# A change to a kernel

A Trainium2 kernel in Tile. Each change is traced through the code before it is run; then its result is given, and at the end why.

## The inputs

From the reference program:

~~~python
D_MODEL = 1024
BATCH = 1
SEQ = 1024
DEPTH = 1
HEAD_DIM = 64
HEADS_PER_GROUP = 8
DILATED_GROUPS = ((128, 1), (512, 4), (2048, 16))
N_ATTN_HEADS = HEADS_PER_GROUP * len(DILATED_GROUPS)
ATTN_QKV_WIDTH = N_ATTN_HEADS * HEAD_DIM
ATTN_OUT_WIDTH = HEADS_PER_GROUP * HEAD_DIM
N_FOURIER_GROUPS = 4
FOURIER_GROUP_DIM = 128
FOURIER_WIDTH = N_FOURIER_GROUPS * FOURIER_GROUP_DIM
D_FF = 4 * D_MODEL
NUM_BUCKETS = 32
REL_MAX_DISTANCE = 1024
Q_OFF = 0
K_OFF = Q_OFF + ATTN_QKV_WIDTH
V_OFF = K_OFF + ATTN_QKV_WIDTH
F_OFF = V_OFF + ATTN_QKV_WIDTH
GA_OFF = F_OFF + FOURIER_WIDTH
GF_OFF = GA_OFF + D_MODEL
IN_WIDTH = GF_OFF + D_MODEL
DEEPNORM_ALPHA = (2 * DEPTH) ** 0.25
DEEPNORM_BETA = (8 * DEPTH) ** -0.25
LN_EPS = 1e-5
NEG_INF = -1e30
kernel_name = "hybrid_fourier_dilated_attn_encoder"
_drawn_inputs = setup_inputs
def setup_inputs(seed: int = 0) -> dict:
    key = jax.random.key(seed)
    ks = jax.random.split(key, 16)
    f32 = jnp.float32
    nrm = lambda k, shape, scale: jax.random.normal(k, shape, f32) * scale
    return {
        "x": nrm(ks[0], (BATCH, SEQ, D_MODEL), 1.0),
        "rel_bias": nrm(ks[1], (NUM_BUCKETS, N_ATTN_HEADS), 0.1),
        "w_in": nrm(ks[2], (DEPTH, D_MODEL, IN_WIDTH), D_MODEL ** -0.5),
        "w_fourier_out": nrm(ks[3], (DEPTH, FOURIER_WIDTH, D_MODEL), DEEPNORM_BETA * FOURIER_WIDTH ** -0.5),
        "w_attn_out": nrm(ks[4], (DEPTH, ATTN_OUT_WIDTH, D_MODEL), DEEPNORM_BETA * ATTN_OUT_WIDTH ** -0.5),
        "w_out": nrm(ks[5], (DEPTH, D_MODEL, D_MODEL), DEEPNORM_BETA * D_MODEL ** -0.5),
        "ln1_g": 1.0 + nrm(ks[6], (DEPTH, D_MODEL), 0.02),
        "ln1_b": nrm(ks[7], (DEPTH, D_MODEL), 0.02),
        "w_up": nrm(ks[8], (DEPTH, D_MODEL, D_FF), D_MODEL ** -0.5),
        "b_up": nrm(ks[9], (DEPTH, D_FF), 0.02),
        "w_down": nrm(ks[10], (DEPTH, D_FF, D_MODEL), DEEPNORM_BETA * D_FF ** -0.5),
        "b_down": nrm(ks[11], (DEPTH, D_MODEL), 0.02),
        "ln2_g": 1.0 + nrm(ks[12], (DEPTH, D_MODEL), 0.02),
        "ln2_b": nrm(ks[13], (DEPTH, D_MODEL), 0.02),
    }
def setup_inputs(seed=0):
    import zlib
    import numpy as np
    out = dict(_drawn_inputs(seed))
    spreads = {}
    factors = {'rel_bias': 8.0,
     'w_attn_out': 3.436,
     'ln1_b': 2.766,
     'b_up': 4.658,
     'b_down': 3.946,
     'ln2_g': 2.889,
     'ln2_b': 2.747}
    for name, (base, spread) in spreads.items():
        noise = np.random.default_rng([zlib.crc32(name.encode()), seed]).standard_normal(out[name].shape)
        drawn = base * np.exp(spread * noise) if base else spread * noise
        out[name] = __import__('jax').numpy.asarray(drawn.astype(out[name].dtype))
    for name, factor in factors.items():
        out[name] = (out[name] * factor).astype(out[name].dtype)
    return out
~~~

## The kernel

This version passes the check below. Parts that the changes do not touch are left out, as marked.

~~~python
import math
from contextlib import ExitStack
import numpy as np
import concourse.bass as bass
import concourse.tile as tile
from concourse import mybir
from concourse.masks import make_identity
from concourse._compat import with_exitstack
F32 = mybir.dt.float32
F32R = mybir.dt.float32r
AF = mybir.ActivationFunctionType
ALU = mybir.AluOpType
D = 1024
NEG = -1e30
ALPHA = 2 ** 0.25
EPS = 1e-5
QK_SCALE = 0.125
NE = 1024
E_OFF = (0, 384, 768)
PB = {"mm": 3, "s": 2, "pt": 2, "o": 1}
BANKS = ("mm", "mm", "mm", "s", "s", "pt", "pt", "o")
@with_exitstack
def tile_hybrid_layer(ctx, tc, a, out):
    nc = tc.nc
    const = ctx.enter_context(tc.tile_pool(name="const", bufs=1))
    ring = ctx.enter_context(tc.tile_pool(name="ring", bufs=1))
    dram = ctx.enter_context(tc.tile_pool(name="dram", bufs=1, space=bass.MemoryType.DRAM))
    psum = ctx.enter_context(tc.tile_pool(name="psum", bufs=1, space=bass.MemoryType.PSUM))
    serial = [0]
    def nm(s):
        serial[0] += 1
        return f"{s}_{serial[0]}"
    def T(tag, bufs, cols):
        def make(shape, dt=F32, name=tag):
            assert math.prod(shape[1:]) <= cols, (tag, shape)
            return ring.tile(shape, dt, tag=tag, bufs=bufs, name=nm(name))
        return make
    U = T("U", 31, 1032)
    wr = T("wr", 3, 1028)
    wh = T("wh", 5, 1024)
    wl = T("wl", 5, 1024)
    half = T("S", 8, 512)
    tmp = T("PT", 6, 514)
    def ps(tag):
        return psum.tile([128, 512], F32, tag=tag, bufs=PB[tag], name=nm("p" + tag))
    def split(src, h, l):
        nc.scalar.copy(h, src)
        nc.vector.tensor_tensor(l, src, h.bitcast(F32), op=ALU.subtract)
    def weights(src, shape):
        r = wr(shape)
        nc.sync.dma_start(r, src)
        h, l = wh(shape, F32R), wl(shape, F32R)
        split(r, h, l)
        return h, l
    def mm3(o, lh, ll, rh, rl, first, last):
        nc.tensor.matmul(o, lh, rh, start=first, stop=False)
        nc.tensor.matmul(o, lh, rl, start=False, stop=False)
        nc.tensor.matmul(o, ll, rh, start=False, stop=last)
    zero = const.tile([128, 1], F32, name="zero")
    nc.vector.memset(zero, 0.0)
    eps = const.tile([128, 1], F32, name="eps")
    nc.vector.memset(eps, EPS)
    warm = const.tile([128, 1], F32, name="warm")
    nc.scalar.copy(warm, zero)
    ident = const.tile([128, 128], F32, name="ident")
    make_identity(nc, ident)
    xh, xl = [], []
    def v_cols(g, t):
        if g == 0:
            return slice(64 + 128 * t, 192 + 128 * t)
        if g == 1:
            r, b = divmod(t, 2)
            return slice(512 * b + r, 512 * b + r + 509, 4)
        return slice(t, t + 1017, 8)
    def v_lhs(g, t, k):
        if g == 0 and t == 7:
            return xeh[:, k, :], xel[:, k, :]
        c = v_cols(g, t)
        return xh[k][:, c], xl[k][:, c]
    def v_alloc():
        return [U([128, 2, 512], name="v") for _ in range(4)]
    V = {0: v_alloc()}
    xTk = a["xT"].rearrange("(k p) n -> p k n", p=128)
    accs = [ps(t) for t in BANKS]
    vw = {}
    for k in range(8):
        x = wr([128, 1024])
        xh.append(U([128, 1024], F32R, "xh"))
        xl.append(U([128, 1024], F32R, "xl"))
        if k == 0:
            w0 = tmp([128, 512]), tmp([128, 512])
            for c in range(2):
                s = slice(512 * c, 512 * c + 512)
                nc.sync.dma_start(x[:, s], a["xT"][0:128, s])
                nc.sync.dma_start(w0[c], a["wv"][0, 0, :, c])
                split(x[:, s], xh[0][:, s], xl[0][:, s])
                vw[c] = tmp([128, 512], F32R), tmp([128, 512], F32R)
                split(w0[c], *vw[c])
            xeh, xel = U([128, 8, 128], F32R, "xe"), U([128, 8, 128], F32R, "xe")
            xer = wr([128, 8, 128])
            nc.sync.dma_start(xer[:, :, 0:64], xTk[:, :, 960:1024])
            nc.sync.dma_start(xer[:, :, 64:128], xTk[:, :, 0:64])
            split(xer, xeh, xel)
        else:
            nc.sync.dma_start(x, a["xT"][128 * k:128 * k + 128])
            split(x, xh[k], xl[k])
            if k % 2 == 0:
                w = weights(a["wv"][0, k // 2], [128, 2, 512])
                for c in range(2):
                    vw[k + c] = w[0][:, c], w[1][:, c]
        for t in range(8):
            mm3(accs[t], *v_lhs(0, t, k), *vw[k], k == 0, k == 7)
    for t in range(8):
        (nc.vector.tensor_copy if t % 2 else nc.scalar.copy)(V[0][t // 2][:, t % 2], accs[t])
    def values(g):
        V[g] = v_alloc()
        w = [weights(a["wv"][g, u], [128, 2, 512]) for u in range(4)]
        for t in range(8):
            p = ps("mm")
            for k in range(8):
                mm3(p, *v_lhs(g, t, k), w[k // 2][0][:, k % 2], w[k // 2][1][:, k % 2], k == 0, k == 7)
            (nc.vector.tensor_copy if t % 2 else nc.scalar.copy)(V[g][t // 2][:, t % 2], p)
    bd = dram.tile([24, NE], F32, name="bd")
    chan = const.tile([128, 129], F32, name="chan")
    def bias_rows():
        nc.sync.dma_start(chan, a["chan"])
        rb = const.tile([33, 24], F32, name="rb")
        nc.vector.memset(rb[32:33], NEG)
        nc.sync.dma_start(rb[0:32], a["rel_bias"])
        e = wr([33, NE])
        nc.sync.dma_start(e, a["onehot"])
        rows = U([24, NE])
        for c in range(2):
            p = ps("pt")
            nc.tensor.matmul(p[0:24], rb, e[:, 512 * c:512 * c + 512], start=True, stop=True)
            nc.vector.tensor_copy(rows[:, 512 * c:512 * c + 512], p[0:24])
        nc.sync.dma_start(bd, rows)
    def bias_tile(g, hp):
        n = 128 if g == 2 else 256
        b = tmp([128, 2, 256], name="bias")
        for hh in range(2):
            off = bd.offset + (8 * g + 2 * hp + hh) * NE + E_OFF[g]
            nc.sync.dma_start(b[:, hh, :n], bass.AP(tensor=bd.tensor, offset=off, ap=[[1, 128], [1, n]]))
        return b
    od = dram.tile([3, 4, 128, 1024], F32, name="od")
    sd = dram.tile([3, 4, 4, 1024], F32, name="sd")
    def project(g, hp):
        qk = []
        for i in range(2):
            w = weights(a["wqk"][g, hp, i], [128, 8, 128])
            t = U([128, 1024], name="qk")
            for c in range(2):
                p = ps("mm")
                for k in range(8):
                    mm3(p, w[0][:, k], w[1][:, k], xh[k][:, 512 * c:512 * c + 512],
                        xl[k][:, 512 * c:512 * c + 512], k == 0, k == 7)
                if g == 0:
                    o, v = t[:, 512 * c:512 * c + 512], p
                elif g == 1:
                    o = t.rearrange("p (r j) -> p r j", r=4)[:, :, 128 * c:128 * c + 128]
                    v = p.rearrange("p (j r) -> p r j", r=4)
                else:
                    o = t.rearrange("p (a n) -> p a n", a=8)[:, :, 64 * c:64 * c + 64]
                    v = p.rearrange("p (n a) -> p a n", a=8)
                if i == 0:
                    nc.scalar.mul(o, v, QK_SCALE)
                else:
                    nc.scalar.copy(o, v)
# ... lines 169 to 183 left out
    def attention(g, hp, q, k, bias):
        st = const.tile([128, 2, 2, 8], F32, tag="st", bufs=2, name=nm("st"))
# ... lines 186 to 209 left out
        acc = {}
# ... lines 211 to 214 left out
                p = ps("pt")
# ... lines 216 to 269 left out
        p = ps("pt")
# ... lines 271 to 273 left out
        for kh in range(4):
# ... lines 275 to 282 left out
            else:
                nc.scalar.dma_start(dst.rearrange("(q a n) -> a q n", q=4, a=8),
                                    rows.rearrange("a (q n) -> a q n", q=4))
    def proj_half(w, c, tag="mm"):
        p = ps(tag)
        for k in range(8):
            mm3(p, w[0][:, k], w[1][:, k], xh[k][:, 512 * c:512 * c + 512], xl[k][:, 512 * c:512 * c + 512],
                k == 0, k == 7)
        return p
    def gates(name, d, make):
        w = weights(a[name][d], [128, 8, 128])
        g = []
        for c in range(2):
            p = proj_half(w, c)
            s = make([128, 512], name="gate")
            nc.scalar.activation(s, p, AF.Sigmoid)
            g.append(s)
        return g
    def fourier_weights(dh):
        wa, wb, we = (wr([128, 2, 512]) for _ in range(3))
# ... lines 303 to 306 left out
        nc.vector.tensor_tensor(we, wa, wb, op=ALU.add)
        nc.vector.tensor_tensor(wb, wa, wb, op=ALU.subtract)
        w4 = {}
        for key, src in (("e", we), ("o", wb)):
# ... lines 311 to 319 left out
    todo = [(g, hp) for g in range(3) for hp in range(4)]
    cur = project(0, 0)
    bias_rows()
    for i, (g, hp) in enumerate(todo):
        bias = bias_tile(g, hp)
# ... lines 325 to 332 left out
    ad = dram.tile([3, 8, 1024], F32, name="ad")
# ... lines 334 to 342 left out
        def token(t, g):
            return t.rearrange("p (r j) -> p j r", r=(1, 4, 8)[g])
        def group(t, g):
            return t.rearrange("p (j r) -> p j r", r=(1, 4, 8)[g])
# ... lines 347 to 392 left out
            p = ps(("pt", "s")[d % 2])
# ... lines 394 to 401 left out
    mid = ps("mm")
# ... lines 403 to 411 left out
    def table(name, i, n):
        r = wr([128, 2, n])
        nc.sync.dma_start(r, a[name][i])
        h, l = U([128, 2, n], F32R, name), U([128, 2, n], F32R, name)
        nc.scalar.copy(h, r)
        nc.gpsimd.tensor_tensor(l, r, h.bitcast(F32), op=ALU.subtract)
        tables[name].append((h, l))
    accs = [ps(t) for t in ("s", "s", "pt", "pt", "o", "mm", "mm", "mm")]
    for k in range(8):
# ... lines 421 to 431 left out
        for t in range(4):
            s = slice(128 * t, 128 * t + 128)
            mm3(accs[t][:, :260], eh[:, 0, s], el[:, 0, s], ch[:, :260], cl[:, :260], k == 0, k == 7)
        for t in range(4):
            s = slice(128 * t, 128 * t + 128)
            mm3(accs[4 + t][:, :256], eh[:, 1, s], el[:, 1, s], ch[:, 260:], cl[:, 260:], k == 0, k == 7)
        if k % 2:
            table(*(("cos", 0, 514), ("cos", 1, 514), ("sin", 0, 512), ("sin", 1, 512))[k // 2])
# ... lines 440 to 442 left out
    a4h = const.tile([128, 4, 4], F32R, name="a4h")
    a4l = const.tile([128, 4, 4], F32R, name="a4l")
    for t in range(4):
        split(accs[t][:, 4:260], abh[t // 2][:, t % 2, 0:256], abl[t // 2][:, t % 2, 0:256])
        split(accs[t][:, 0:4], a4h[:, t], a4l[:, t])
    for t in range(4):
        split(accs[4 + t][:, :256], abh[t // 2][:, t % 2, 256:512], abl[t // 2][:, t % 2, 256:512])
    CC = ((0, 258), (258, 514))
    pth, ptl = U([128, 2, 514], F32R, "pth"), U([128, 2, 514], F32R, "ptl")
    qth, qtl = U([128, 2, 512], F32R, "qth"), U([128, 2, 512], F32R, "qtl")
    p4 = tmp([128, 514], F32R, "p4")
    nc.vector.tensor_copy(p4, zero.to_broadcast([128, 514]))
    for m in range(3):
        M = 4 if m == 2 else 128
        for ci, (c0, c1) in enumerate(CC):
            p = ps(("mm", "s")[ci])[:M, :c1 - c0]
            for t in range(4):
                ms = slice(0, 4) if m == 2 else slice(4 + 128 * m, 132 + 128 * m)
                if m == 2:
                    lh, ll = a4h[:, t], a4l[:, t]
                else:
                    lh, ll = (v[t // 2][:, t % 2, 128 * m:128 * m + 128] for v in (abh, abl))
                mm3(p, lh, ll, cosh[t // 2][:, t % 2, c0:c1], cosl[t // 2][:, t % 2, c0:c1], t == 0, False)
            nc.tensor.matmul(p, mh5[:, ms], alt[:, c0:c1], start=False, stop=False)
            nc.tensor.matmul(p, ml5[:, ms], alt[:, c0:c1], start=False, stop=True)
            if m < 2:
                split(p, pth[:, m, c0:c1], ptl[:, m, c0:c1])
            else:
                nc.scalar.copy(p4[0:4, c0:c1], p)
                nc.scalar.copy(p4[64:68, c0:c1], p)
                nc.vector.tensor_tensor(p4[32:36, c0:c1], p, p4[0:4, c0:c1].bitcast(F32), op=ALU.subtract)
    for m in range(2):
        p = ps("pt")
        for t in range(4):
            lh, ll = (v[t // 2][:, t % 2, 256 + 128 * m:384 + 128 * m] for v in (abh, abl))
            mm3(p, lh, ll, sinh[t // 2][:, t % 2], sinl[t // 2][:, t % 2], t == 0, t == 3)
        split(p, qth[:, m], qtl[:, m])
    merged = []
    for d in range(8):
        if d == 1:
            group_weights()
        gate = gates("wgf", d, tmp) if d else gate_f0
        if d == 3:
            w4n = fourier_weights(1)
        if d % 4 == 0:
            w4, ws = w4n
        dc = slice(128 * (d % 4), 128 * (d % 4) + 128)
        yp = []
        for c0, c1 in CC:
            p = ps("s")[:, :c1 - c0]
            for m in range(2):
                mm3(p, w4["e"][0][:, m, dc], w4["e"][1][:, m, dc], pth[:, m, c0:c1], ptl[:, m, c0:c1], m == 0, False)
            nc.tensor.matmul(p, ws[0:68, dc], p4[0:68, c0:c1], start=False, stop=True)
            yp.append(p)
        p = ps("pt")
        for m in range(2):
            mm3(p, w4["o"][0][:, m, dc], w4["o"][1][:, m, dc], qth[:, m], qtl[:, m], m == 0, m == 1)
        yq = tmp([128, 512])
        nc.scalar.copy(yq, p)
        y = U([128, 1024], name="mg")
        nc.vector.tensor_tensor(y[:, 0:258], yp[0], yq[:, 0:258], op=ALU.subtract)
        nc.vector.tensor_tensor(y[:, 258:512], yp[1][:, 0:254], yq[:, 258:512], op=ALU.subtract)
        nc.vector.tensor_copy(y[:, 512:513], yp[1][:, 254:255])
        nc.vector.tensor_tensor(y[:, 1023:766:-1], yp[0][:, 1:258], yq[:, 1:258], op=ALU.add)
        nc.vector.tensor_tensor(y[:, 766:512:-1], yp[1][:, 0:254], yq[:, 258:512], op=ALU.add)
        for c in range(2):
            s = slice(512 * c, 512 * c + 512)
            nc.vector.tensor_tensor(y[:, s], y[:, s], gate[c], op=ALU.mult)
        merged.append(y)
        if d in (1, 3, 5):
            combine(d // 2)
    gate_a0 = gates("wga", 0, tmp)
    combine(3)
    def attn_out(d, gate):
        dc = slice(128 * (d % 2), 128 * (d % 2) + 128)
        for c in range(2):
            s = slice(512 * c, 512 * c + 512)
            p = ps("s")
            for hp in range(4):
                mm3(p, wo[0][:, hp, dc], wo[1][:, hp, dc], ath[hp][:, s], atl[hp, c], hp == 0, hp == 3)
            nc.vector.tensor_tensor(gate[c], gate[c], p, op=ALU.mult)
            nc.vector.tensor_tensor(merged[d][:, s], merged[d][:, s], gate[c], op=ALU.add)
    prev = None
    for d in range(8):
        g = gates("wga", d, tmp) if d else gate_a0
        if d:
            attn_out(d - 1, prev)
        if d % 2 == 0:
            wo = weights(a["wao"][d // 2], [128, 4, 256])
        prev = g
    attn_out(7, prev)
    mgh, mgl = {}, {}
    for c in range(2):
        for d in range(8):
            if d % 2 == 0:
                mgh[c, d // 2] = U([128, 2, 512], F32R, "mgh")
                mgl[c, d // 2] = U([128, 2, 512], F32R, "mgl")
            split(merged[d][:, 512 * c:512 * c + 512], mgh[c, d // 2][:, d % 2], mgl[c, d // 2][:, d % 2])
    def row(name):
        t = U([128, 1024], name=name)
        src = a[name]
        nc.sync.dma_start(t, bass.AP(tensor=src.tensor, offset=src.offset, ap=[[0, 128], [1, 1024]]))
        return t
    def norm_stats(z, halves=(0, 1), st=None):
        if st is None:
            st = const.tile([128, 2, 6], F32, tag="lnst", bufs=2, name=nm("lnst"))
        for i in halves:
            nc.vector.bn_stats(st[:, i], z[:, 512 * i:512 * i + 512])
        return st
    def norm_scale(st, also=None):
        q = const.tile([128, 6], F32, tag="lnq", bufs=2, name=nm("lnq"))
        nc.vector.bn_aggr(q[:, 0:2], st)
        v, r, t = q[:, 1:2], q[:, 2:3], q[:, 3:4]
        nc.scalar.activation(r, v, AF.Sqrt, bias=eps)
        nc.vector.tensor_scalar(q[:, 4:5], v, EPS, None, op0=ALU.add)
        v = q[:, 4:5]
        nc.vector.reciprocal(r, r)
        nc.vector.scalar_tensor_tensor(t, r, r, v, op0=ALU.mult, op1=ALU.mult)
        nc.vector.tensor_scalar(t, t, -0.5, 1.5, op0=ALU.mult, op1=ALU.add)
        nc.vector.tensor_tensor(r, r, t, op=ALU.mult)
        if also is None:
            return q[:, 0:1], r
        nc.vector.tensor_scalar(q[:, 5:6], r, also, None, op0=ALU.mult)
        return q[:, 0:1], r, q[:, 5:6]
    g1, b1, bdn = row("ln1_g"), row("ln1_b"), row("b_down")
    nc.vector.scalar_tensor_tensor(bdn, b1, ALPHA, bdn, op0=ALU.mult, op1=ALU.add)
    bup = const.tile([128, 32], F32, name="bup")
    nc.sync.dma_start(bup, a["b_up"])
    wup = {}
    acc = []
    h1h, h1l = {}, {}
    late = []
    def transposed(hf, t, h):
        tc_ = slice(128 * t, 128 * t + 128)
        for q in range(2):
            p = ps("s")
            for i in range(4):
                k = 4 * q + i
                nc.tensor.transpose(p[:, 128 * i:128 * i + 128], h[:, 128 * k:128 * k + 128], ident)
            for i in range(2):
                dp = 2 * q + i
                if t == 0:
                    h1h[hf, dp] = U([128, 2, 512], F32R, "h1h")
                    h1l[hf, dp] = U([128, 2, 512], F32R, "h1l")
                split(p[:, 256 * i:256 * i + 256].rearrange("p (d n) -> p d n", d=2),
                      h1h[hf, dp][:, :, tc_], h1l[hf, dp][:, :, tc_])
    for hf in range(2):
        zs = [U([128, 1024], name="z") for _ in range(4)]
        for c in range(2):
            s = slice(512 * c, 512 * c + 512)
            w = [weights(a["wout"][c, u], [128, 2, 512]) for u in range(4)]
            if hf and c:
                wup[0] = weights(a["wup"][0], [128, 8, 128])
            for t in range(4):
                p = ps("mm")
                tc_ = slice(128 * t, 128 * t + 128)
                xr = tmp([128, 512])
                nc.sync.dma_start(xr, a["xr"][512 * hf + 128 * t:512 * hf + 128 * t + 128, s])
                for k in range(8):
                    mm3(p, mgh[hf, k // 2][:, k % 2, tc_], mgl[hf, k // 2][:, k % 2, tc_],
                        w[k // 2][0][:, k % 2], w[k // 2][1][:, k % 2], k == 0, k == 7)
                if len(late) > 1 or late and c == 0:
                    transposed(*late.pop(0))
                nc.vector.scalar_tensor_tensor(zs[t][:, s], xr, ALPHA, p, op0=ALU.mult, op1=ALU.add)
                if hf and c and t == 3:
                    wup[1] = weights(a["wup"][1], [128, 8, 128])
                if c == 1:
                    h = U([128, 1024], name="h1")
                    mu, r, ra = norm_scale(norm_stats(zs[t]), ALPHA)
                    nc.vector.scalar_tensor_tensor(h, zs[t], mu, g1, op0=ALU.subtract, op1=ALU.mult)
                    ac = zs[t]
                    nc.scalar.mul(ac, h, ra)
                    if t < 3:
                        nc.scalar.mul(h, h, r)
                        nc.gpsimd.tensor_tensor(h, h, b1, op=ALU.add)
                    else:
                        nc.vector.scalar_tensor_tensor(h, h, r, b1, op0=ALU.mult, op1=ALU.add)
                    nc.gpsimd.tensor_tensor(ac, ac, bdn, op=ALU.add)
                    acc.append(ac)
                    late.append((hf, t, h))
    hid = {}
    def up(fs):
        w = {f: wup[f] if f in wup else weights(a["wup"][f], [128, 8, 128]) for f in fs}
        for f in fs:
            hid[f] = U([128, 1024], F32R, "hid"), []
        for c in range(2):
            while c and late:
                transposed(*late.pop(0))
            for f in fs:
                p = ps("mm")
                for k in range(8):
                    mm3(p, w[f][0][:, k], w[f][1][:, k], h1h[c, k // 2][:, k % 2], h1l[c, k // 2][:, k % 2],
                        k == 0, k == 7)
                r, q = tmp([128, 512]), tmp([128, 512])
                nc.scalar.activation(r, p, AF.Relu, bias=bup[:, f:f + 1])
                nc.vector.tensor_tensor(q, r, r, op=ALU.mult)
                l = half([128, 512], F32R, "hidl")
                split(q, hid[f][0][:, 512 * c:512 * c + 512], l)
                hid[f][1].append(l)
    def down(fs, after):
        w = [weights(a["wdn"][f], [128, 1024]) for f in fs]
        for t in range(8):
            for c in range(2):
                s = slice(512 * c, 512 * c + 512)
                p = ps(("s", "pt")[c])
                for i, f in enumerate(fs):
                    hh, ls = hid[f]
                    mm3(p, hh[:, 128 * t:128 * t + 128], ls[t // 4][:, 128 * (t % 4):128 * (t % 4) + 128],
                        w[i][0][:, s], w[i][1][:, s], i == 0, i == len(fs) - 1)
                nc.vector.tensor_tensor(acc[t][:, s], acc[t][:, s], p, op=ALU.add)
            after(t)
    groups = [range(f, f + 2) for f in range(0, 28, 2)] + [range(28, 32)]
    up(groups[0])
    for i, fs in enumerate(groups):
        if i + 1 < len(groups):
            for f in groups[i + 1][::2]:
                up((f, f + 1))
            down(fs, lambda t: None)
        else:
            g2, b2 = row("ln2_g"), row("ln2_b")
            def finish(t):
                z = acc[t]
                mu, r = norm_scale(norm_stats(z))
                for c in range(2):
                    s = slice(512 * c, 512 * c + 512)
                    nc.vector.scalar_tensor_tensor(z[:, s], z[:, s], mu, g2[:, s], op0=ALU.subtract, op1=ALU.mult)
                    if t < 7:
                        nc.scalar.mul(z[:, s], z[:, s], r)
                        nc.gpsimd.tensor_tensor(z[:, s], z[:, s], b2[:, s], op=ALU.add)
                    else:
                        nc.vector.scalar_tensor_tensor(z[:, s], z[:, s], r, b2[:, s], op0=ALU.mult, op1=ALU.add)
                    nc.sync.dma_start(out[128 * t:128 * t + 128, s], z[:, s])
            down(fs, finish)
def onehot():
    half_ = 16
    def bucket(rel):
        rel = np.asarray(rel)
        ret = np.where(rel > 0, half_, 0)
        n = np.abs(rel)
        f = np.maximum(n, 1).astype(np.float32)
        large = 8 + (np.log(f / 8) / math.log(1024 / 8) * (half_ - 8)).astype(np.int32)
        return (ret + np.where(n < 8, n, np.minimum(large, half_ - 1))).astype(np.int32)
    e = np.zeros((33, NE), np.float32)
    for g, dil in ((0, 1), (1, 4)):
        for i in range(384):
            dd = 191 - i
            e[bucket(dd * dil) if abs(dd) <= 64 else 32, E_OFF[g] + i] = 1
    for i in range(256):
        dd = 127 - i
        e[32 if dd % 2 else bucket(dd // 2 * 16), E_OFF[2] + i] = 1
    return e
def layouts(x, rel_bias, w_in, w_fourier_out, w_attn_out, w_out, ln1_g, ln1_b, w_up, b_up, w_down, b_down, ln2_g, ln2_b):
    c = lambda v: np.ascontiguousarray(v, dtype=np.float32)
    wi = np.asarray(w_in[0])
    a = {}
# ... lines 698 to 710 left out
    a["w64"] = c(w4[:, :, 64].transpose(2, 0, 1, 3).reshape(2, 4, 512))
    n = np.arange(512)[:, None]
    k = np.arange(514)[None, :]
    ang = 2 * np.pi * ((n * k) % 1024) / 1024
    cos = np.cos(ang) * (k < 513)
    a["cos"] = c(cos.reshape(2, 2, 128, 514).transpose(0, 2, 1, 3))
    a["sin"] = c(np.sin(ang[:, :512]).reshape(2, 2, 128, 512).transpose(0, 2, 1, 3))
    a["alt"] = c(np.where(k < 513, 1 - 2 * (k % 2), 0))
    ch = np.arange(128)[:, None]
    ac = 2 * np.pi * ((ch * np.arange(65)[None]) % 128) / 128
    a["chan"] = c(np.concatenate([np.cos(ac[:, 64:65]), np.cos(ac[:, :64]),
                                  np.sin(ac[:, :64])], 1) / math.sqrt(1024 * 128))
    a["wao"] = c(np.asarray(w_attn_out[0]).reshape(4, 128, 4, 256).transpose(2, 1, 0, 3))
    a["wout"] = c(np.asarray(w_out[0]).reshape(4, 2, 128, 2, 512).transpose(3, 0, 2, 1, 4))
    a["wup"] = c(np.asarray(w_up[0]).reshape(8, 128, 32, 128).transpose(2, 1, 0, 3))
    a["wdn"] = c(np.asarray(w_down[0]).reshape(32, 128, 1024))
    a["b_up"] = c(np.asarray(b_up[0]).reshape(32, 128).T)
    for name, v in (("ln1_g", ln1_g), ("ln1_b", ln1_b), ("b_down", b_down), ("ln2_g", ln2_g), ("ln2_b", ln2_b)):
        a[name] = c(v[0])
    return a
def kernel(**inputs):
    import concourse.bacc as _bacc
    import concourse.tile as _tile
    from concourse import mybir as _mybir
    from concourse.bass_utils import run_bass_kernel_spmd as _run
    nc = _bacc.Bacc("TRN2", target_bir_lowering=False, num_devices=1)
    arrays, aps = {}, {}
    for name, v in layouts(**inputs).items():
        arrays[f"in_{name}_dram"] = v
        aps[name] = nc.dram_tensor(f"in_{name}_dram", v.shape, _mybir.dt.from_np(v.dtype), kind="ExternalInput").ap()
    out = nc.dram_tensor("out_0_dram", (1024, 1024), F32, kind="ExternalOutput").ap()
    with _tile.TileContext(nc) as tc:
        tile_hybrid_layer(tc, aps, out)
    r = _run(nc, [arrays], core_ids=[0])
    return r.results[0]["out_0_dram"].reshape(1, 1024, 1024)
~~~

## The check

Each version is built for the chip and then run in the instruction-level simulator with its race detector on. The run must end, and the outputs must be finite and agree with the reference within bounds. A version can fail by a data race, a semaphore race, a deadlock, NaN or inf, wrong values, a read of memory that it has not written, or a refusal by the build. The simulator fills memory that was never written with NaN and refuses most reads of bytes that still belong to an earlier tile. Tile gives a tile its slot at its first write; tiles of one tag take their slots in the order in which the code first writes them, while other ready work may be reordered; a deadlock over slots is found when the kernel is built.

## Change 1, to the kernel above

~~~diff
--- before.py
+++ after.py
@@ -23,22 +23,22 @@
 def tile_hybrid_layer(ctx, tc, a, out):
     nc = tc.nc
     const = ctx.enter_context(tc.tile_pool(name="const", bufs=1))
-    ring = ctx.enter_context(tc.tile_pool(name="ring", bufs=1))
+    ring_scope = tc.tile_pool(name="ring", bufs=1)
+    pools = {"ring": ring_scope.__enter__()}
     dram = ctx.enter_context(tc.tile_pool(name="dram", bufs=1, space=bass.MemoryType.DRAM))
     psum = ctx.enter_context(tc.tile_pool(name="psum", bufs=1, space=bass.MemoryType.PSUM))
     serial = [0]
     def nm(s):
         serial[0] += 1
         return f"{s}_{serial[0]}"
-    def T(tag, bufs, cols):
+    def T(tag, bufs, cols, pool="ring"):
         def make(shape, dt=F32, name=tag):
             assert math.prod(shape[1:]) <= cols, (tag, shape)
-            return ring.tile(shape, dt, tag=tag, bufs=bufs, name=nm(name))
+            return pools[pool].tile(shape, dt, tag=tag, bufs=bufs, name=nm(name))
         return make
     U = T("U", 31, 1032)
     wr = T("wr", 3, 1028)
-    wh = T("wh", 5, 1024)
-    wl = T("wl", 5, 1024)
+    wh = wl = T("w", 10, 1024)
     half = T("S", 8, 512)
     tmp = T("PT", 6, 514)
     def ps(tag):
@@ -52,10 +52,10 @@
         h, l = wh(shape, F32R), wl(shape, F32R)
         split(r, h, l)
         return h, l
-    def mm3(o, lh, ll, rh, rl, first, last):
-        nc.tensor.matmul(o, lh, rh, start=first, stop=False)
-        nc.tensor.matmul(o, lh, rl, start=False, stop=False)
-        nc.tensor.matmul(o, ll, rh, start=False, stop=last)
+    def mm3(o, lh, ll, rh, rl, first, last, on=False):
+        nc.tensor.matmul(o, lh, rh, start=first, stop=False, skip_group_check=on)
+        nc.tensor.matmul(o, lh, rl, start=False, stop=False, skip_group_check=on)
+        nc.tensor.matmul(o, ll, rh, start=False, stop=last, skip_group_check=on)
     zero = const.tile([128, 1], F32, name="zero")
     nc.vector.memset(zero, 0.0)
     eps = const.tile([128, 1], F32, name="eps")
@@ -538,8 +538,8 @@
                 mgh[c, d // 2] = U([128, 2, 512], F32R, "mgh")
                 mgl[c, d // 2] = U([128, 2, 512], F32R, "mgl")
             split(merged[d][:, 512 * c:512 * c + 512], mgh[c, d // 2][:, d % 2], mgl[c, d // 2][:, d % 2])
-    def row(name):
-        t = U([128, 1024], name=name)
+    def row(name, make=U):
+        t = make([128, 1024], name=name)
         src = a[name]
         nc.sync.dma_start(t, bass.AP(tensor=src.tensor, offset=src.offset, ap=[[0, 128], [1, 1024]]))
         return t
@@ -568,10 +568,10 @@
     nc.vector.scalar_tensor_tensor(bdn, b1, ALPHA, bdn, op0=ALU.mult, op1=ALU.add)
     bup = const.tile([128, 32], F32, name="bup")
     nc.sync.dma_start(bup, a["b_up"])
-    wup = {}
-    acc = []
-    h1h, h1l = {}, {}
+    accd = dram.tile([8, 128, 1024], F32, name="accd")
     late = []
+    raw = {}
+    TB = {n: ([], []) for n in ("B11", "B21", "T2", "T3", "T4", "T1", "B22")}
     def transposed(hf, t, h):
         tc_ = slice(128 * t, 128 * t + 128)
         for q in range(2):
@@ -582,17 +582,73 @@
             for i in range(2):
                 dp = 2 * q + i
                 if t == 0:
-                    h1h[hf, dp] = U([128, 2, 512], F32R, "h1h")
-                    h1l[hf, dp] = U([128, 2, 512], F32R, "h1l")
-                split(p[:, 256 * i:256 * i + 256].rearrange("p (d n) -> p d n", d=2),
-                      h1h[hf, dp][:, :, tc_], h1l[hf, dp][:, :, tc_])
+                    raw[hf, dp] = U([128, 2, 512], name="h1t")
+                (nc.vector.tensor_copy if i else nc.scalar.copy)(
+                    raw[hf, dp][:, :, tc_], p[:, 256 * i:256 * i + 256].rearrange("p (d n) -> p d n", d=2))
+        if hf == 0 and t == 3:
+            for dp in range(4):
+                h_, l_ = U([128, 2, 512], F32R, "tb"), U([128, 2, 512], F32R, "tb")
+                split(raw[0, dp], h_, l_)
+                for v, x in zip(TB["B21" if dp // 2 else "B11"], (h_, l_)):
+                    v.append(x)
+        if hf == 1 and t % 2:
+            for i in range(2):
+                token_blocks(i, t // 2)
+    def token_blocks(i, e):
+        cs = slice(256 * e, 256 * e + 256)
+        b11, b21, b12, b22 = (raw[f, d][:, :, cs] for f, d in ((0, i), (0, 2 + i), (1, i), (1, 2 + i)))
+        sub = nc.vector.tensor_tensor
+        def put(name, src, eng=nc.vector):
+            if e == 0:
+                for v in TB[name]:
+                    v.append(U([128, 2, 512], F32R, "tb"))
+            h_, l_ = (v[i][:, :, cs] for v in TB[name])
+            nc.scalar.copy(h_, src)
+            eng.tensor_tensor(l_, src, h_.bitcast(F32), op=ALU.subtract)
+        t3 = tmp([128, 2, 256], name="t3")
+        nc.gpsimd.tensor_tensor(t3, b22, b12, op=ALU.subtract)
+        sub(b12, b12, b11, op=ALU.subtract)
+        sub(b11, b22, b12, op=ALU.subtract)
+        put("T2", b11)
+        put("T3", t3, nc.gpsimd)
+        sub(b21, b21, b11, op=ALU.subtract)
+        put("T4", b21)
+        put("T1", b12)
+        put("B22", b22, nc.gpsimd)
+    def weight_blocks(pair, out, which):
+        wa = wr([128, 1024], name="wup")
+        nc.sync.dma_start(wa, a["wup"][2 * pair].rearrange("p k c -> p (k c)"))
+        if which:
+            wb = wr([128, 1024], name="wup")
+            nc.sync.dma_start(wb, a["wup"][2 * pair + 1].rearrange("p k c -> p (k c)"))
+        def put(name, src):
+            t = out[name] = wh([128, 2, 512], F32R, "wb")
+            split(src, t[:, 0], t[:, 1])
+        pool = nc.gpsimd.tensor_tensor
+        a11, a12 = wa[:, :512], wa[:, 512:]
+        if which != 1:
+            put("A11", a11)
+            put("A12", a12)
+        if which == 0:
+            return
+        a21, a22 = wb[:, :512], wb[:, 512:]
+        s3 = tmp([128, 512], name="s3")
+        pool(s3, a11, a21, op=ALU.subtract)
+        pool(a21, a21, a22, op=ALU.add)
+        pool(a11, a21, a11, op=ALU.subtract)
+        put("S2", a11)
+        put("S1", a21)
+        put("S3", s3)
+        pool(a12, a12, a11, op=ALU.subtract)
+        put("S4", a12)
+        put("A22", a22)
+    START = 4
+    WB = [{} for _ in range(16)]
     for hf in range(2):
         zs = [U([128, 1024], name="z") for _ in range(4)]
         for c in range(2):
             s = slice(512 * c, 512 * c + 512)
             w = [weights(a["wout"][c, u], [128, 2, 512]) for u in range(4)]
-            if hf and c:
-                wup[0] = weights(a["wup"][0], [128, 8, 128])
             for t in range(4):
                 p = ps("mm")
                 tc_ = slice(128 * t, 128 * t + 128)
@@ -604,8 +660,9 @@
                 if len(late) > 1 or late and c == 0:
                     transposed(*late.pop(0))
                 nc.vector.scalar_tensor_tensor(zs[t][:, s], xr, ALPHA, p, op0=ALU.mult, op1=ALU.add)
-                if hf and c and t == 3:
-                    wup[1] = weights(a["wup"][1], [128, 8, 128])
+                if hf and c and t == 2:
+                    for x in range(START):
+                        weight_blocks(x, WB[x], 0)
                 if c == 1:
                     h = U([128, 1024], name="h1")
                     mu, r, ra = norm_scale(norm_stats(zs[t]), ALPHA)
@@ -618,61 +675,210 @@
                     else:
                         nc.vector.scalar_tensor_tensor(h, h, r, b1, op0=ALU.mult, op1=ALU.add)
                     nc.gpsimd.tensor_tensor(ac, ac, bdn, op=ALU.add)
-                    acc.append(ac)
+                    nc.sync.dma_start(accd[4 * hf + t], ac)
                     late.append((hf, t, h))
-    hid = {}
-    def up(fs):
-        w = {f: wup[f] if f in wup else weights(a["wup"][f], [128, 8, 128]) for f in fs}
-        for f in fs:
-            hid[f] = U([128, 1024], F32R, "hid"), []
+    def block_steps(pair):
+        w = WB[pair]
+        ba, bb = bup[:, 2 * pair:2 * pair + 1], bup[:, 2 * pair + 1:2 * pair + 2]
+        bank, part = {}, {}
+        def product(x, y, b, tag=None):
+            first = tag is not None
+            if first:
+                bank[b] = ps(tag)
+            for k in range(4):
+                ks = slice(128 * k, 128 * k + 128)
+                h_, l_ = (v[k // 2][:, k % 2] for v in TB[y])
+                mm3(bank[b], w[x][:, 0, ks], w[x][:, 1, ks], h_, l_, first and k == 0, k == 3, True)
+        def keep(name):
+            part[name] = tmp([128, 512], name="part")
+            nc.scalar.copy(part[name], bank["x"])
+        def done(name, src, bias):
+            r, q = tmp([128, 512]), half([128, 512], name="q")
+            nc.scalar.activation(r, src, AF.Relu, bias=bias)
+            nc.vector.tensor_tensor(q, r, r, op=ALU.mult)
+            return q
+        def joined(name, b):
+            t = part[name]
+            nc.vector.tensor_tensor(t, t, bank[b], op=ALU.add)
+            return t
+        pool = nc.gpsimd.tensor_tensor
+        q = {}
+        strassen = pair < PAIRS
+        def save(name, t):
+            if strassen:
+                nc.sync.dma_start(qd[pair, NAMES.index(name)], t)
+        def plain(i, c, t):
+            if not strassen:
+                nc.sync.dma_start(qp[2 * (pair - PAIRS) + i, :, 512 * c:512 * c + 512], t)
+        def step0():
+            product("A11", "B11", "x", "o" if pair == 3 else "mm")
+            keep("r1")
+            product("A12", "B21", "y", "pt")
+            q[11] = done("A11", joined("r1", "y"), ba)
+            save("A11", q[11])
+            plain(0, 0, q[11])
+        def step1():
+            product("S2", "T2", "x")
+            keep("r2")
+            product("S1", "T1", "z", "s")
+            product("S3", "T3", "x")
+            keep("r3")
+            q[22] = done("A22", joined("r3", "z"), bb)
+            save("A22", q[22])
+            plain(1, 1, q[22])
+        def step2():
+            product("S4", "B22", "z")
+            q[21] = done("A21", joined("r2", "z"), ba)
+            plain(0, 1, q[21])
+            if strassen:
+                s3 = half([128, 512], name="q")
+                pool(s3, q[11], q[21], op=ALU.subtract)
+                save("S3", s3)
+                pool(q[21], q[21], q[22], op=ALU.add)
+                save("S1", q[21])
+                pool(q[11], q[21], q[11], op=ALU.subtract)
+                save("S2", q[11])
+            product("A22", "T4", "x")
+            q[12] = done("A12", bank["x"], bb)
+            save("A12", q[12])
+            plain(1, 0, q[12])
+            if strassen:
+                s4 = half([128, 512], name="q")
+                pool(s4, q[12], q[11], op=ALU.subtract)
+                save("S4", s4)
+        return [step0, step1, step2]
+    NAMES = ("A11", "A12", "S2", "S3", "A22", "S1", "S4")
+    PAIRS = 14
+    qd = dram.tile([PAIRS, 7, 128, 512], F32, name="qd")
+    qp = dram.tile([32 - 2 * PAIRS, 128, 1024], F32, name="qp")
+    for x in range(START):
+        weight_blocks(x, WB[x], 0)
+    steps = [block_steps(x) for x in range(16)]
+    for x in range(START):
+        while x == 1 and late:
+            transposed(*late.pop(0))
+        steps[x][0]()
+    for x in range(16):
+        if x < START:
+            weight_blocks(x, WB[x], 1)
+        nxt = x + 1
+        if START <= nxt < 16:
+            weight_blocks(nxt, WB[nxt], 2)
+        steps[x][1]()
+        if START <= nxt < 16:
+            steps[nxt][0]()
+        steps[x][2]()
+        WB[x].clear()
+    ring_scope.__exit__(None, None, None)
+    pools["down"] = ctx.enter_context(tc.tile_pool(name="down", bufs=1, reuse_waits="tile"))
+    ac, ar, asp = (T(n, b, 1024, "down") for n, b in (("acc", 8), ("ar", 4), ("as", 10)))
+    br, bsp, bt, rows = (T(n, b, 1024, "down") for n, b in (("br", 12), ("bs", 10), ("bt", 2), ("row", 2)))
+    acc = []
+    for t in range(8):
+        acc.append(ac([128, 1024], name="acc"))
+        nc.sync.dma_start(acc[t], accd[t])
+    def a_block(name, pair):
+        r = ar([128, 2, 512])
+        nc.sync.dma_start(r, qd[pair:pair + 2, NAMES.index(name)].rearrange("b p n -> p b n"))
+        h_, l_ = asp([128, 2, 512], F32R), asp([128, 2, 512], F32R)
+        nc.scalar.copy(h_, r)
+        nc.gpsimd.tensor_tensor(l_, r, h_.bitcast(F32), op=ALU.subtract)
+        return h_, l_
+    def b_raw(pair):
+        r = {}
+        for i in range(2):
+            for c in range(2):
+                t = r[i, c] = br([128, 2, 512])
+                nc.sync.dma_start(t, a["wdn"][2 * pair + i:2 * pair + i + 3:2, :, 512 * c:512 * c + 512]
+                                  .rearrange("b p n -> p b n"))
+        return r
+    def b_split(src):
+        h_, l_ = bsp([128, 2, 512], F32R), bsp([128, 2, 512], F32R)
+        split(src, h_, l_)
+        return h_, l_
+    ORDER = (("A11", "B11"), ("A12", "B21"), ("S2", "T2"), ("S3", "T3"), ("A22", "T4"), ("S1", "T1"), ("S4", "B22"))
+    def b_block(name, r):
+        b11, b12, b21, b22 = r[0, 0], r[0, 1], r[1, 0], r[1, 1]
+        sub = nc.vector.tensor_tensor
+        if name == "B11":
+            return b_split(b11)
+        if name == "B21":
+            return b_split(b21)
+        if name == "T2":
+            t3 = r["t3"] = bt([128, 2, 512])
+            nc.gpsimd.tensor_tensor(t3, b22, b12, op=ALU.subtract)
+            sub(b11, t3, b11, op=ALU.add)
+            return b_split(b11)
+        if name == "T3":
+            return b_split(r["t3"])
+        if name == "T4":
+            sub(b21, b21, b11, op=ALU.subtract)
+            return b_split(b21)
+        if name == "T1":
+            sub(b12, b22, b11, op=ALU.subtract)
+            return b_split(b12)
+        return b_split(b22)
+    def add_up(p0, n):
+        r = [b_raw(p0 + d) for d in range(0, n, 2)]
+        def blocks(i):
+            x, y = ORDER[i]
+            return [a_block(x, p0 + d) for d in range(0, n, 2)], [b_block(y, v) for v in r]
+        bank = {}
+        chain, side = ("s", "s", "pt", "pt"), ("mm", "mm", "mm", "o")
+        def product(tags, new, lo, c, A, B):
+            for t in range(4):
+                if new:
+                    bank[tags, t] = ps(tags[t])
+                p = bank[tags, t]
+                ts = slice(128 * t, 128 * t + 128)
+                for d in range(n // 2):
+                    for e in range(2):
+                        mm3(p, A[d][0][:, e, ts], A[d][1][:, e, ts], B[d][0][:, e], B[d][1][:, e],
+                            new and d == e == 0, d == n // 2 - 1 and e == 1, True)
+                z = acc[t + lo][:, 512 * c:512 * c + 512]
+                nc.vector.tensor_tensor(z, z, p, op=ALU.add)
+        todo = ((chain, True, 0, 0), (side, True, 0, 0), (chain, False, 0, 1), (chain, False, 4, 1),
+                (chain, False, 4, 0), (side, True, 4, 1), (side, False, 0, 1))
+        nxt = blocks(0)
+        for i, how in enumerate(todo):
+            cur = nxt
+            if i < 6:
+                nxt = blocks(i + 1)
+            product(*how, *cur)
+    for p0, n in ((0, 4), (4, 4), (8, 4), (12, 2)):
+        add_up(p0, n)
+    g2, b2 = row("ln2_g", rows), row("ln2_b", rows)
+    def finish(t):
+        z = acc[t]
+        mu, r = norm_scale(norm_stats(z))
         for c in range(2):
-            while c and late:
-                transposed(*late.pop(0))
-            for f in fs:
-                p = ps("mm")
-                for k in range(8):
-                    mm3(p, w[f][0][:, k], w[f][1][:, k], h1h[c, k // 2][:, k % 2], h1l[c, k // 2][:, k % 2],
-                        k == 0, k == 7)
-                r, q = tmp([128, 512]), tmp([128, 512])
-                nc.scalar.activation(r, p, AF.Relu, bias=bup[:, f:f + 1])
-                nc.vector.tensor_tensor(q, r, r, op=ALU.mult)
-                l = half([128, 512], F32R, "hidl")
-                split(q, hid[f][0][:, 512 * c:512 * c + 512], l)
-                hid[f][1].append(l)
-    def down(fs, after):
-        w = [weights(a["wdn"][f], [128, 1024]) for f in fs]
-        for t in range(8):
-            for c in range(2):
-                s = slice(512 * c, 512 * c + 512)
-                p = ps(("s", "pt")[c])
-                for i, f in enumerate(fs):
-                    hh, ls = hid[f]
-                    mm3(p, hh[:, 128 * t:128 * t + 128], ls[t // 4][:, 128 * (t % 4):128 * (t % 4) + 128],
-                        w[i][0][:, s], w[i][1][:, s], i == 0, i == len(fs) - 1)
-                nc.vector.tensor_tensor(acc[t][:, s], acc[t][:, s], p, op=ALU.add)
-            after(t)
-    groups = [range(f, f + 2) for f in range(0, 28, 2)] + [range(28, 32)]
-    up(groups[0])
-    for i, fs in enumerate(groups):
-        if i + 1 < len(groups):
-            for f in groups[i + 1][::2]:
-                up((f, f + 1))
-            down(fs, lambda t: None)
-        else:
-            g2, b2 = row("ln2_g"), row("ln2_b")
-            def finish(t):
-                z = acc[t]
-                mu, r = norm_scale(norm_stats(z))
-                for c in range(2):
-                    s = slice(512 * c, 512 * c + 512)
-                    nc.vector.scalar_tensor_tensor(z[:, s], z[:, s], mu, g2[:, s], op0=ALU.subtract, op1=ALU.mult)
-                    if t < 7:
-                        nc.scalar.mul(z[:, s], z[:, s], r)
-                        nc.gpsimd.tensor_tensor(z[:, s], z[:, s], b2[:, s], op=ALU.add)
-                    else:
-                        nc.vector.scalar_tensor_tensor(z[:, s], z[:, s], r, b2[:, s], op0=ALU.mult, op1=ALU.add)
-                    nc.sync.dma_start(out[128 * t:128 * t + 128, s], z[:, s])
-            down(fs, finish)
+            s = slice(512 * c, 512 * c + 512)
+            nc.vector.scalar_tensor_tensor(z[:, s], z[:, s], mu, g2[:, s], op0=ALU.subtract, op1=ALU.mult)
+            if t < 7:
+                nc.scalar.mul(z[:, s], z[:, s], r)
+                nc.gpsimd.tensor_tensor(z[:, s], z[:, s], b2[:, s], op=ALU.add)
+            else:
+                nc.vector.scalar_tensor_tensor(z[:, s], z[:, s], r, b2[:, s], op0=ALU.mult, op1=ALU.add)
+            nc.sync.dma_start(out[128 * t:128 * t + 128, s], z[:, s])
+    rest = []
+    for f in range(2 * PAIRS, 32):
+        x, y = ar([128, 1024]), br([128, 1024])
+        nc.sync.dma_start(x, qp[f - 2 * PAIRS])
+        nc.sync.dma_start(y, a["wdn"][f])
+        v = [asp([128, 1024], F32R) for _ in range(2)] + [bsp([128, 1024], F32R) for _ in range(2)]
+        nc.scalar.copy(v[0], x)
+        nc.gpsimd.tensor_tensor(v[1], x, v[0].bitcast(F32), op=ALU.subtract)
+        split(y, v[2], v[3])
+        rest.append(v)
+    for t in range(8):
+        for c in range(2):
+            s = slice(512 * c, 512 * c + 512)
+            ts = slice(128 * t, 128 * t + 128)
+            p = ps(("s", "pt")[c])
+            for i, (xh_, xl_, yh_, yl_) in enumerate(rest):
+                mm3(p, xh_[:, ts], xl_[:, ts], yh_[:, s], yl_[:, s], i == 0, i == len(rest) - 1)
+            nc.vector.tensor_tensor(acc[t][:, s], acc[t][:, s], p, op=ALU.add)
+        finish(t)
 def onehot():
     half_ = 16
     def bucket(rel):
~~~

### Trace

1. The hunks in order:
 - The `ring` pool is entered by hand and reached through `pools`. `wh` and `wl` merge into tag `w` (10 slots). `U` stays at 31, `wr` 3, `S` 8, `PT` 6.
 - `mm3` gains `on`, passed as `skip_group_check`.
 - `row` gains `make`.
 - `acc`, `h1h` and `h1l` go. DRAM `accd`, dict `raw` and table `TB` of seven names come in.
 - `transposed` copies PSUM to `raw` (tag `U`), splits B11/B21, and calls `token_blocks`.
 - `token_blocks` makes T2, T3, T4, T1, B22 from `U`. `weight_blocks` makes A and S blocks from `w`.
 - The `wout` loop calls `weight_blocks(x, WB[x], 0)` at t == 2. `zs` goes to `accd`.
 - `up`/`down` become `block_steps` with DRAM `qd`, `qp`. Then `ring` closes and pool `down` holds `acc`, `ar`, `as`, `br`, `bs`, `bt`, `row`, with `add_up`, `finish` and `rest`.

2. Merged tag `w`. Are 10 slots enough? In the `wout` loop four `weights` take 8. At t == 2 two are free, and eight A11/A12 tiles are written. A second loop `for x in range(START): weight_blocks(x, WB[x], 0)` replaces these dictionary entries, so the first eight are never read by TensorE and each is free after its own split. Repeated work, no cycle. At x = 3, five S/A22 tiles plus seven of pair 4 make 12. The last two wait for `steps[3][1]` to read S2, S1 and S3, and that step needs nothing of pair 4. Closed.

3. Algebra of the first product. `a["wup"]` is (f, p, k, c), so `wa[:, :512]` is k 0–3. `pool(a21, a21, a22, op=ALU.add)` is S1, then S2 = S1 − A11, S3 = A11 − A21, S4 = A12 − S2. Token side: `sub(b12, b12, b11...)` is T1, `sub(b11, b22, b12...)` is T2, t3 = B22 − B12, and `sub(b21, b21, b11...)` is B21 − T2. Bank x holds A11·B11, then + S2·T2 (kept as r2), then + S3·T3 (kept as r3), then + A22·(B21 − T2). Bank z holds S1·T1, then + S4·B22. So q11 = x1 + y, q22 = r3 + z, q21 = r2 + z, q12 = x, which is Winograd's form. Biases `ba` for q11, q21 and `bb` for q22, q12 match the feature rows. Values are right.

4. PSUM. Pairs 0 to 2 hold the three `mm` banks for x and pair 3 holds `o`. Pair 4 takes `mm` after pair 0 has finished. `y` is on `pt`, `z` on `s`, one group per bank, with start only on the first matmul when a tag is given. By the Trainium skill a later matmul without the first flag adds where the written bit is set, so with `skip_group_check` set, as on these matmuls, adding after a read of the partial sum is legal. Closed.

5. Tag `S`. q11 of pairs 0–3 (4 slots), then q22, q21, s3, q12 of pair 0 make 8. The ninth, s4, waits for s3, q22 or q21, whose readers and saves come earlier. Closed.

6. Order of `late`. hf 0: t = 2 pops (0,0), t = 3 pops (0,1). hf 1, c 0 pops (0,2), then (0,3). hf 1, c 1: at t = 0 and t = 1 the list is too short to pop. t = 2 pops (1,0), t = 3 pops (1,1). (1,2) and (1,3) are popped before `steps[1][0]`. So `token_blocks(i, 0)` is emitted at t = 3 of the last `wout` loop and `token_blocks(i, 1)` from (1,3). Data reach each before its read.

7. Tag `U`, 31 slots, each tile one slot. Who is live while `token_blocks(·, 0)` writes?
 - `raw[hf, dp]`: dp = 2q + i runs 0 to 3 for each hf, so 8 tiles. All are read again by `token_blocks(·, 1)`, through `cs = slice(256 * e, ...)` with e = 1, so none can be released before it.
 - B11 and B21: `h_, l_ = U(...), U(...)` for four dp, 8 tiles. `product("A11", "B11", ...)` and `product("A12", "B21", ...)` read them for all 16 pairs, so they live on.
 - New: `if e == 0: for v in TB[name]: v.append(U(...))`, five names × two lists × two values of i = 20 tiles, read by every pair's step1 and step2.

8. Do these overlap? Run the order. By i = 0, 10 new tiles are wanted beside 16 held: 26. Also live are `g1`, `b1`, `bdn` (t = 3's normalisation still needs them, and it is emitted later), `zs[3]` (its c = 0 half is already written), and `h` of (1,2), which waits in `late`: 5 more, 31. For i = 1 the next tile, T2's h of i = 1, wants a 32nd slot.

9. Could something release first? `mgh`/`mgl` of hf 1 were already counted as gone, since t = 3's matmuls precede. `g1`, `b1`, `bdn` and `zs[3]` go only after `h` of (1,3), a `U` tile whose first write follows the 20 in code order, so it cannot overtake them. `h` of (1,2) goes after `transposed(1, 2)`, which needs `s` banks and existing `raw` tiles only; that could run ahead and give one slot. No more come. Even with all five gone, 8 + 8 + 20 = 36 exceeds 31.

10. Could the `raw` tiles go sooner? `token_blocks(·, 1)` reads `raw` and writes the same tb tiles after e = 0's first writes. `raw[0, dp]` and `raw[1, dp]` have both halves used, and the release depends on all accessors. Its e = 1 work also needs `raw[1]` filled by (1,3), whose `h` lies behind the 20 in the tag's order. Could the tb tiles go? Their last readers are products of pair 15, which need e = 1 to be complete. The wait closes on itself: tb tile → free `U` slot → `raw` or row released → `h` of (1,3) → tb tile first written. This is a cycle on every schedule.

11. Pool `down`: 8 + 4 + 10 + 12 + 10 + 2 + 2 = 48 tiles of 4096 bytes = 196,608. The old ring took 31·4128 + 3·4128 + 40,960 + 16,384 + 6·2080 = 210,176 beside the same constants, so space is no issue. `todo` in `add_up` adds P1 to C11, P1 + P6 to C12 and so on in the same scheme, with `chain` reused and `side` holding P2, then S1·T1, then + S4·B22. It is not reached before the finding.

12. Weighing. Algebra, banks and the other tags hold up. The slot count of `U` does not: 36 tiles must coexist in 31 slots, and the tag order shuts out the only releases. This is certain and is met when slots are assigned at build. The forecast is a deadlock over slots.

Verdict before the run: it deadlocks (chance of passing: 6 in 100).

### Result

The version deadlocked.

~~~text
DeadlockException: Deadlock detected!
Tile tb_1210_7650 (needed by I-7652, InstTensorTensor from kernel.py::607) is waiting for a slot of tag 'U' of pool 'ring' (bufs=31); all of that tag's slots are held by b_down_1047_6791, h1t_1097_7087, h1t_1098_7089, h1t_1100_7096, h1t_1101_7098, h1t_1173_7514, h1t_1174_7516, h1t_1176_7523, h1t_1177_7525, ln1_b_1046_6789, ln1_g_1045_6787, tb_1136_7291, tb_1137_7292, tb_1138_7295, tb_1139_7296, tb_1140_7299, tb_1141_7300, tb_1142_7303, tb_1143_7304, tb_1198_7624, tb_1199_7625, tb_1200_7628, tb_1201_7629, tb_1202_7633, tb_1203_7634, tb_1204_7637, tb_1205_7638, tb_1206_7641, tb_1207_7642, tb_120 [cut]
Tile wup_1280_8034 (needed by I-8035, InstDMACopy from kernel.py::623) is waiting for a slot of tag 'wr' of pool 'ring' (bufs=3); all of that tag's slots are held by wup_1260_7917, wup_1261_7919, wup_1279_8032.
Tile ppt_1257_7898 (needed by I-7899, InstMatmult from kernel.py::56) is waiting for a slot of tag 'pt' of pool 'psum' (bufs=2); all of that tag's slots are held by ppt_1247_7830, ppt_1252_7864.
If the tiles on a line above must be live at the same time, raise bufs= for their tag or give some of them another tag.
  line 948, in kernel: with _tile.TileContext(nc) as tc:
~~~

## Trying a fix

Steps 7 to 10 found it: `tb_1210_7650` is a later `e == 0` tile, waiting while the eight `h1t`, earlier `tb` tiles, `ln1_g_1045_6787`, `ln1_b_1046_6789` and `b_down_1047_6791` hold tag `U` (31); the list is cut. The `wr` and `pt` lines follow from it.

~~~diff
--- before.py
+++ after.py
@@ -592,19 +592,17 @@
                 for v, x in zip(TB["B21" if dp // 2 else "B11"], (h_, l_)):
                     v.append(x)
-        if hf == 1 and t % 2:
+        if hf == 1 and t == 3:
             for i in range(2):
-                token_blocks(i, t // 2)
-    def token_blocks(i, e):
-        cs = slice(256 * e, 256 * e + 256)
-        b11, b21, b12, b22 = (raw[f, d][:, :, cs] for f, d in ((0, i), (0, 2 + i), (1, i), (1, 2 + i)))
+                token_blocks(i)
+    def token_blocks(i):
+        b11, b21, b12, b22 = (raw[f, d] for f, d in ((0, i), (0, 2 + i), (1, i), (1, 2 + i)))
         sub = nc.vector.tensor_tensor
         def put(name, src, eng=nc.vector):
-            if e == 0:
-                for v in TB[name]:
-                    v.append(U([128, 2, 512], F32R, "tb"))
-            h_, l_ = (v[i][:, :, cs] for v in TB[name])
+            for v in TB[name]:
+                v.append(U([128, 2, 512], F32R, "tb"))
+            h_, l_ = (v[i] for v in TB[name])
             nc.scalar.copy(h_, src)
             eng.tensor_tensor(l_, src, h_.bitcast(F32), op=ALU.subtract)
-        t3 = tmp([128, 2, 256], name="t3")
+        t3 = U([128, 2, 512], name="t3")
         nc.gpsimd.tensor_tensor(t3, b22, b12, op=ALU.subtract)
         sub(b12, b12, b11, op=ALU.subtract)
~~~

With `token_blocks` run once, after `transposed(1, 3)`, the last `h` no longer queues behind the `tb` tiles. Block 0 peaks near 26; its four `raw` tiles then go, leaving 22. Block 1 has `t3` and the first six `tb` tiles at 29, then frees `raw` before the rest; 28 remain. Arithmetic and bytes stay the same. The weight ring, `PT` and the new `down` pool are reached for the first time, so a hidden fault there is the main risk. Chance of passing: 75 in 100.

The patched version passed the check.

The run confirms that the deadlock is gone and the outputs agree; the patched version was not run on a chip. The patch cures the fault and keeps `U` at 31. It gives up the half-width pass beside the last `wout` loop. No run tested moving `t3` to `U` alone. The forecast's "reached for the first time" is false of the weight ring: `wup_1260_7917` already held a `wr` slot. It is false of `PT` too: `tb_1198_7624` to `tb_1207_7642`, the ten tiles of block 0, already had slots, and two of them are first written from `t3`, which was a `PT` tile.

## Why change 1 failed

The deciding rule is the stated Tile order: tiles of one tag are first written in the order in which the code writes them. A later `U` tile cannot overtake an earlier one that waits for a slot, even when the later tile leads to the only releases that would suffice.

Before the change, `transposed` split straight from PSUM into sixteen `h1h` and `h1l` tiles. No `raw` copy had to outlive a first half, so no second table was first written between the first half and the last `h`.

On a chip. The build stops while the instructions are being ordered, so no program exists and nothing reaches a chip.

The trace in hindsight. The verdict of a deadlock was right. Steps 9 and 10 decided it: `h` of (1,3) sits behind the twenty new `tb` tiles, and each `raw` tile waits for the second half. The total of 36 in step 12 decides only together with that order. The patched version still makes the eight `raw` tiles and all 28 `tb` tiles from 31 slots, because block 0's four `raw` tiles can go without any tile of block 1, and block 1's own begin to go while its later `tb` tiles are still to be written. The first four alone would not do, since 22 + 10 is 32. An early `transposed(1, 2)` gives one slot and does not suffice, as step 9 held. The pool `down` and `add_up` of step 11 were first run in the patched version, which passed.

To carry over. When a change fills a table of long-lived tiles in two halves from one tag, check whether any tile the second half needs is first written after the first half's tiles in that tag. If so, count every slot the first half demands, and allow only the releases that need no tile first written later in that tag.
